# Stick-breaking attention pipeline: regrouped softplus activations on ScalarE and reordered cumulative-sum and value matmuls on TensorE

A Trainium2 kernel in raw Bass, reviewed for correctness before it was run.

## The reference

~~~python
import jax, jax.numpy as jnp
from jax import lax
import numpy as np
D_MODEL = 1024
BATCH = 1
SEQ = 1024
DEPTH = 1
MIX_WIDTH = D_MODEL
RET_WIDTH = MIX_WIDTH // 2
RET_HEADS = 4
RET_HEAD_DIM = RET_WIDTH // RET_HEADS
SB_WIDTH = MIX_WIDTH - RET_WIDTH
SB_HEADS = 8
SB_HEAD_DIM = SB_WIDTH // SB_HEADS
IN_PROJ_WIDTH = 4 * RET_WIDTH + 3 * SB_WIDTH
RET_CHUNK = 128
SB_BLOCK = 128
ROPE_BASE = 10000.0
N_EXPERTS = 32
TOP_K = 4
D_FF = D_MODEL
SWIGLU_LIMIT = 7.0
SWIGLU_ALPHA = 1.702
MOE_BLOCK = 128
EPS = 1e-6
kernel_name = "hymba_retention_stickbreaking_moe"
def rmsnorm(x, g):
    xf = x.astype(jnp.float32)
    y = xf * lax.rsqrt(jnp.mean(xf * xf, axis=-1, keepdims=True) + EPS)
    return (y * g.astype(jnp.float32)).astype(x.dtype)
def rotary(x, pos):
    half = x.shape[-1] // 2
    inv_freq = ROPE_BASE ** (-jnp.arange(half, dtype=jnp.float32) / half)
    ang = pos.astype(jnp.float32)[:, None] * inv_freq[None, :]
    cos = jnp.cos(ang)[None, :, None, :]
    sin = jnp.sin(ang)[None, :, None, :]
    xf = x.astype(jnp.float32)
    x1, x2 = xf[..., :half], xf[..., half:]
    out = jnp.concatenate([x1 * cos - x2 * sin, x1 * sin + x2 * cos], axis=-1)
    return out.astype(x.dtype)
def retention_chunkwise(q, k, v):
    b, s, h, d = q.shape
    nc = s // RET_CHUNK
    log_gamma = jnp.log(1.0 - 2.0 ** (-5.0 - jnp.arange(h, dtype=jnp.float32)))
    idx = jnp.arange(RET_CHUNK, dtype=jnp.float32)
    diff = idx[:, None] - idx[None, :]
    intra = jnp.where(diff >= 0, jnp.exp(log_gamma[:, None, None] * jnp.maximum(diff, 0.0)), 0.0)
    q_decay = jnp.exp(log_gamma[:, None] * (idx + 1.0))
    k_decay = jnp.exp(log_gamma[:, None] * (RET_CHUNK - 1.0 - idx))
    chunk_decay = jnp.exp(log_gamma * RET_CHUNK)
    def to_chunks(t):
        return t.astype(jnp.float32).reshape(b, nc, RET_CHUNK, h, d).transpose(1, 0, 3, 2, 4)
    qc, kc, vc = to_chunks(q), to_chunks(k) * (d ** -0.5), to_chunks(v)
    def step(state, inp):
        qi, ki, vi = inp
        scores = jnp.einsum('bhnd,bhmd->bhnm', qi, ki) * intra[None]
        inner = jnp.einsum('bhnm,bhme->bhne', scores, vi)
        cross = jnp.einsum('bhnd,bhde->bhne', qi, state) * q_decay[None, :, :, None]
        new_state = state * chunk_decay[None, :, None, None] + jnp.einsum(
            'bhmd,bhme->bhde', ki * k_decay[None, :, :, None], vi)
        return new_state, inner + cross
    init = jnp.zeros((b, h, d, d), jnp.float32)
    _, out = lax.scan(step, init, (qc, kc, vc))
    return out.transpose(1, 0, 3, 2, 4).reshape(b, s, h, d).astype(q.dtype)
def stick_breaking_attention(q, k, v):
    b, s, h, d = q.shape
    nb = s // SB_BLOCK
    q_blocks = q.reshape(b, nb, SB_BLOCK, h, d).transpose(1, 0, 3, 2, 4)
    kt = k.transpose(0, 2, 1, 3)
    vt = v.transpose(0, 2, 1, 3)
    key_pos = jnp.arange(s)
    scale = d ** -0.5
    def block(args):
        q_blk, start = args
        z = jnp.einsum('bhqd,bhkd->bhqk', q_blk, kt).astype(jnp.float32) * scale
        q_pos = start + jnp.arange(SB_BLOCK)
        causal = key_pos[None, :] < q_pos[:, None]
        log_one_minus = jnp.where(causal, jax.nn.log_sigmoid(-z), 0.0)
        log_remaining = lax.cumsum(log_one_minus, axis=3, reverse=True) - log_one_minus
        weights = jnp.where(causal, jnp.exp(jax.nn.log_sigmoid(z) + log_remaining), 0.0)
        return jnp.einsum('bhqk,bhkd->bhqd', weights.astype(vt.dtype), vt)
    out = lax.map(block, (q_blocks, jnp.arange(nb) * SB_BLOCK))
    return out.transpose(1, 0, 3, 2, 4).reshape(b, s, h, d)
def hybrid_mixer(x, norm_g, w_in, ret_norm_g, sb_q_norm_g, sb_k_norm_g, w_out):
    b, s, _ = x.shape
    hx = rmsnorm(x, norm_g)
    proj = hx @ w_in
    splits = [RET_WIDTH * i for i in range(1, 5)] + [4 * RET_WIDTH + SB_WIDTH * i for i in range(1, 3)]
    rq, rk, rv, rg, sq, sk, sv = jnp.split(proj, splits, axis=-1)
    pos = jnp.arange(s)
    rq = rotary(rq.reshape(b, s, RET_HEADS, RET_HEAD_DIM), pos)
    rk = rotary(rk.reshape(b, s, RET_HEADS, RET_HEAD_DIM), pos)
    rv = rv.reshape(b, s, RET_HEADS, RET_HEAD_DIM)
    ret = rmsnorm(retention_chunkwise(rq, rk, rv), ret_norm_g)
    ret = ret.reshape(b, s, RET_WIDTH) * jax.nn.silu(rg)
    sq = rmsnorm(sq.reshape(b, s, SB_HEADS, SB_HEAD_DIM), sb_q_norm_g)
    sk = rmsnorm(sk.reshape(b, s, SB_HEADS, SB_HEAD_DIM), sb_k_norm_g)
    sv = sv.reshape(b, s, SB_HEADS, SB_HEAD_DIM)
    sb = stick_breaking_attention(sq, sk, sv).reshape(b, s, SB_WIDTH)
    mixed = jnp.concatenate([ret, sb.astype(ret.dtype)], axis=-1)
    return mixed @ w_out
def moe_ffn(x, norm_g, w_router, b_router, w_gate_up, b_gate_up, w_down, b_down):
    b, s, d = x.shape
    t = b * s
    xf = rmsnorm(x, norm_g).reshape(t, d)
    logits = (xf @ w_router + b_router).astype(jnp.float32)
    top_logits, top_idx = lax.top_k(logits, TOP_K)
    top_w = jax.nn.softmax(top_logits, axis=-1)
    n_assign = t * TOP_K
    flat_e = top_idx.reshape(-1)
    flat_tok = jnp.arange(n_assign, dtype=jnp.int32) // TOP_K
    flat_w = top_w.reshape(-1)
    order = jnp.argsort(flat_e, stable=True)
    sorted_e = flat_e[order]
    counts = jnp.bincount(flat_e, length=N_EXPERTS)
    starts = jnp.cumsum(counts) - counts
    padded = (counts + MOE_BLOCK - 1) // MOE_BLOCK * MOE_BLOCK
    padded_end = jnp.cumsum(padded)
    padded_start = padded_end - padded
    dest = padded_start[sorted_e] + jnp.arange(n_assign, dtype=jnp.int32) - starts[sorted_e]
    n_pad = n_assign + N_EXPERTS * MOE_BLOCK
    n_blocks = n_pad // MOE_BLOCK
    slot_tok = jnp.zeros((n_pad,), jnp.int32).at[dest].set(flat_tok[order])
    slot_w = jnp.zeros((n_pad,), jnp.float32).at[dest].set(flat_w[order])
    block_expert = jnp.minimum(
        jnp.searchsorted(padded_end, jnp.arange(n_blocks) * MOE_BLOCK, side='right'), N_EXPERTS - 1)
    x_slots = xf[slot_tok].reshape(n_blocks, MOE_BLOCK, d)
    def expert_block(args):
        xb, e = args
        gu = xb @ w_gate_up[e] + b_gate_up[e]
        gate = jnp.minimum(gu[:, 0::2], SWIGLU_LIMIT)
        up = jnp.clip(gu[:, 1::2], -SWIGLU_LIMIT, SWIGLU_LIMIT)
        hidden = (up + 1.0) * gate * jax.nn.sigmoid(SWIGLU_ALPHA * gate)
        return hidden @ w_down[e] + b_down[e]
    y_slots = lax.map(expert_block, (x_slots, block_expert)).reshape(n_pad, d)
    y = jax.ops.segment_sum(y_slots * slot_w[:, None].astype(y_slots.dtype), slot_tok, num_segments=t)
    return y.reshape(b, s, d).astype(x.dtype)
def setup_inputs(seed: int = 0) -> dict:
    key = jax.random.key(seed)
    ks = jax.random.split(key, 16)
    f32 = jnp.float32
    nrm = lambda k, shape, scale: jax.random.normal(k, shape, f32) * scale
    return {
        "x": nrm(ks[0], (BATCH, SEQ, D_MODEL), 1.0),
        "attn_norm_g": 1.0 + nrm(ks[1], (DEPTH, D_MODEL), 0.02),
        "w_in": nrm(ks[2], (DEPTH, D_MODEL, IN_PROJ_WIDTH), D_MODEL ** -0.5),
        "ret_norm_g": 1.0 + nrm(ks[3], (DEPTH, RET_HEADS, RET_HEAD_DIM), 0.02),
        "sb_q_norm_g": 1.0 + nrm(ks[4], (DEPTH, SB_HEAD_DIM), 0.02),
        "sb_k_norm_g": 1.0 + nrm(ks[5], (DEPTH, SB_HEAD_DIM), 0.02),
        "w_out": nrm(ks[6], (DEPTH, MIX_WIDTH, D_MODEL), MIX_WIDTH ** -0.5),
        "ffn_norm_g": 1.0 + nrm(ks[7], (DEPTH, D_MODEL), 0.02),
        "w_router": nrm(ks[8], (DEPTH, D_MODEL, N_EXPERTS), D_MODEL ** -0.5),
        "b_router": nrm(ks[9], (DEPTH, N_EXPERTS), 0.01),
        "w_gate_up": nrm(ks[10], (DEPTH, N_EXPERTS, D_MODEL, 2 * D_FF), D_MODEL ** -0.5),
        "b_gate_up": nrm(ks[11], (DEPTH, N_EXPERTS, 2 * D_FF), 0.02),
        "w_down": nrm(ks[12], (DEPTH, N_EXPERTS, D_FF, D_MODEL), D_FF ** -0.5),
        "b_down": nrm(ks[13], (DEPTH, N_EXPERTS, D_MODEL), 0.02),
    }
def reference(x, attn_norm_g, w_in, ret_norm_g, sb_q_norm_g, sb_k_norm_g, w_out,
              ffn_norm_g, w_router, b_router, w_gate_up, b_gate_up, w_down, b_down):
    for l in range(DEPTH):
        x = x + hybrid_mixer(x, attn_norm_g[l], w_in[l], ret_norm_g[l], sb_q_norm_g[l],
                             sb_k_norm_g[l], w_out[l])
        x = x + moe_ffn(x, ffn_norm_g[l], w_router[l], b_router[l], w_gate_up[l],
                        b_gate_up[l], w_down[l], b_down[l])
    return x
_drawn_inputs = setup_inputs
def setup_inputs(seed=0):
    import zlib
    import numpy as np
    out = dict(_drawn_inputs(seed))
    spreads = {}
    factors = {'sb_q_norm_g': 3.553,
     'sb_k_norm_g': 3.606,
     'b_gate_up': 5.857,
     'b_down': 6.631,
     'ret_norm_g': 3.289,
     'b_router': 3.039}
    for name, (base, spread) in spreads.items():
        noise = np.random.default_rng([zlib.crc32(name.encode()), seed]).standard_normal(out[name].shape)
        drawn = base * np.exp(spread * noise) if base else spread * noise
        out[name] = __import__('jax').numpy.asarray(drawn.astype(out[name].dtype))
    for name, factor in factors.items():
        out[name] = (out[name] * factor).astype(out[name].dtype)
    return out
~~~

## The kernel before

This version passed the check below.

Parts that the change does not touch are left out, as marked.

~~~python
from contextlib import ExitStack
import numpy as np
import concourse.bass as bass
from concourse import mybir
F32 = mybir.dt.float32
U32 = mybir.dt.uint32
I32 = mybir.dt.int32
BF16 = mybir.dt.bfloat16
F32R = mybir.dt.float32r
ALU = mybir.AluOpType
ACT = mybir.ActivationFunctionType
X = mybir.AxisListType.X
P = 128
S = 1024
D = 1024
NT = S // P
KD = D // P
RH = 4
SH = 8
HD = 64
NIN = 3584
CH = 512
SL = 256
HT = NT // 2
NE = 32
CAP = 168
HC = CAP // 2
TOPK = 4
NB1 = -(-S // CAP) - 1
NX = TOPK * S // CAP + 1
NI = NE + NX
WIDTHS = (128, 136, 144, 152, 160)
IT_STEPS = 18
EPS = 1e-6
BIG = 1.0e30
GLIM = 7.0
GALPHA = 1.702
C_ID, C_NU, C_NO, C_MB, C_BO, C_LS, C_ON, C_CA = (P * i for i in range(8))
C_IO = 8 * P
C_I32 = C_IO + CAP
C_TID = C_I32 + NE
C_TIL = C_TID + NT
C_GV = C_TIL + NT
C_GO = C_GV + NT * RH
C_TH = C_GO + NT * RH
C_IX = C_TH + NB1
C_N = C_IX + NX
V_AG, V_FG, V_RG, V_SQ, V_SK, V_N = 0, 8, 16, 20, 21, 22
# ... lines 49 to 76 left out
def layer(nc, x, attn_norm_g, w_in, ret_norm_g, sb_q_norm_g, sb_k_norm_g, w_out, ffn_norm_g,
          w_router, b_router, w_gate_up, b_gate_up, w_down, b_down, consts, rope, out):
    with ExitStack() as ctx:
        ctx.enter_context(nc.allow_non_contiguous_dma(reason="small vectors"))
        ctx.enter_context(nc.allow_low_precision(reason="sums of zeros and ones, exact in bfloat16"))
        def sb(name, shape, dt=F32):
            return ctx.enter_context(nc.sbuf_tensor(name, shape, dt))
        def sem(name):
            return ctx.enter_context(nc.semaphore(name))
        with nc.sbuf_tensor("ring_r", [P, 24576], F32R) as ring_r, nc.sbuf_tensor("hx_r", [P, 8192], F32R) as hx_r, \
                nc.sbuf_tensor("mix_r", [P, 8192], F32R) as mix_r, nc.sbuf_tensor("work_r", [P, 9728], F32R) as work_r:
# ... lines 88 to 94 left out
        bank = [ctx.enter_context(nc.psum_tensor(f"bank{i}", [P, 512], F32)) for i in range(8)]
        xn_dram = nc.dram_tensor("xn_scratch", [S, D], F32, kind="Internal").ap()
        ident = cst[:, C_ID:C_ID + P]
        neg_upper = cst[:, C_NU:C_NU + P]
        neg_ones = cst[:, C_NO:C_NO + P]
        mask_bias = cst[:, C_MB:C_MB + P]
        block_ones = cst[:, C_BO:C_BO + P]
# ... lines 102 to 147 left out
        wgt = region(work, 3072, 3, CH)
        sp_hi = region(work_r, 4608, 3, CH)
        sp_lo = region(work_r, 6144, 3, CH)
        neg_upper_r = region(ring_r, 0, P)
        ident_r = region(ring_r, 128, P)
        mask_r = region(ring_r, 256, P)
        k_st = [region(ring_r, at, 2, S) for at in (7168, 1024)]
        q_st = [region(ring_r, at + 2 * S, 2, S) for at in (7168, 1024)]
        q_low = [region(ring_r, at + 4 * S, S) for at in (7168, 1024)]
        later = region(work, 7680, 2, 2, CH)
        x_re = region(work, 0, 2, D)
        x2 = region(work, 2048, 2, D)
# ... lines 160 to 232 left out
        z_zero = sem("z_zero")
        z_later = sem("z_later")
        z_cum = sem("z_cum")
        z_w = sem("z_w")
        z_pv = sem("z_pv")
# ... lines 238 to 285 left out
        T_CHUNKS = (0, 1, 3, 4, 5)
        NSLAB = 2 * 7 * CH // SL
# ... lines 288 to 292 left out
        NG = len(groups)
        end_of = {u["slab"]: g + 1 for g, u in enumerate(groups)}
        SPLIT = {g: u["slab"] + 1 for g, u in enumerate(groups)
                 if u["slab"] + 1 < NSLAB and u["s"] == (0 if u["c"] in T_CHUNKS else 1)}
        QK = [g for g, u in enumerate(groups) if u["c"] in (4, 5)]
        NORM = {g: HT + g for g in range(HT)}
        TURN = {g + 1: HT + g for g in range(HT)}
        RSTEP = {NG // 2 * th + g: (th, t) for th in range(2) for t, g in enumerate((21, 23, 25, 27, 30, 33))}
        def chunk_at(th, t):
            return HT * th + t if 0 <= t < HT else None
        units, chains = [], []
        for pair in range(SH // 2):
            for th in (1, 0):
                top = 4 * th + 3
                chains += [(2 * pair, th), (2 * pair + 1, th)]
                for b in range(top, -1, -1):
                    t0 = max(b * P, th * CH)
                    for par in range(2):
                        units.append(dict(h=2 * pair + par, th=th, b=b, par=par, t0=t0, o0=t0 - th * CH,
                                          diag=b * P >= th * CH, first=b == top, last=b == 0,
                                          step=top - b, chain=len(chains) - 2 + par))
        NU = len(units)
        PAIR = NU // (SH // 2)
# ... lines 316 to 366 left out
        def _(sp_eng):
# ... lines 368 to 395 left out
            e.dma_start(wo, w_out[0].rearrange("(k p) n -> p k n", p=P)).then_inc(wo_in, 16)
            e.wait_ge(z_pv, NU)
            for c in range(4):
                e.dma_start(gu_ring[:, :, c * 512:(c + 1) * 512], gu_r[0, c]).then_inc(gu_in[c], 16)
# ... lines 400 to 421 left out
        def _(e):
# ... lines 423 to 435 left out
            e.wait_ge(prj_free, NG)
            for n, u in enumerate(units):
                lt = later[:, u["par"]]
                rng = slice(u["o0"], CH)
                if u["first"]:
                    if u["chain"] >= 2:
                        last = [m for m, w in enumerate(units) if w["chain"] == u["chain"] - 2][-1]
                        e.wait_ge(z_cum, last + 1)
                        e.wait_ge(z_later, last + 1)
                    e.memset(lt, 0.0).then_inc(z_zero, 1)
                    e.wait_ge(z_zero, u["chain"] + 1)
                elif n >= 2:
                    e.wait_ge(z_later, n - 1)
                    e.wait_ge(z_cum, n - 1)
                e.wait_ge(z_sp, n + 1)
                k = u["step"]
                e.tensor_tensor(lt[:, (k + 1) % 2, rng], lt[:, k % 2, rng], sp[:, n % 3, rng], ALU.add)\
                    .then_inc(z_later, 1)
            def gather():
                for h in range(2):
# ... lines 456 to 494 left out
        def _(e):
            e.dma_start(cst[:, :], consts).then_inc(const_in, 16)
            def square(i):
                e.wait_ge(xt_in[i % HT], 16 * (i // HT + 1))
                if i:
                    e.wait_ge(a_sq, i)
                e.activation(square_dump, x_in[i % HT], ACT.Square, accum_out=ssq[:, i:i + 1]).then_inc(a_sq, 1)
                e.wait_ge(a_ms, i + 1)
                e.activation(ms[:, i:i + 1], ms[:, i:i + 1], ACT.Sqrt).then_inc(a_root, 1)
            def upper_slab(j):
                e.wait_ge(win_in[j % 2], 16 * (j // 2 + 1))
                e.activation(w_hi[j % 2], w_raw[j % 2], ACT.Copy).then_inc(ws_hi, 1)
            def upper_tokens(th):
                e.wait_ge(a_hx, NT * (th + 1))
                if th:
                    e.wait_ge(prj, NG // 2)
                for k in range(0, KD, 2):
                    e.activation(x_hi[:, k:k + 2], x_raw[:, k:k + 2], ACT.Copy).then_inc(xs_hi, 1)
            for i in range(HT):
                square(i)
            upper_slab(0)
            upper_tokens(0)
            for g, u in enumerate(groups):
                th, c = u["th"], u["c"]
                if g == NG // 2:
                    upper_tokens(1)
                if c == 3:
                    e.wait_ge(prj, g + 1)
                    if u["row"] >= 2:
                        e.wait_ge(prj_free, g - 1)
                    else:
                        e.wait_ge(rope_ok, 2 * RH * (th + 1))
                    e.activation(prj_tmp[:, g % 2], bank[g % 3][:, :], ACT.Sigmoid).then_inc(gate_sig, 1)
                if g in QK:
                    q = QK.index(g)
                    if q % 8 == 0:
                        e.preload_act_table_set("natural_log_exp_and_others")
                    e.wait_ge(prj, g + 1)
                    if q % 8 >= 2:
                        e.wait_ge(qk_sum, q - 1)
                    else:
                        e.wait_ge(prj_free, NG // 2 * th + 20)
                    e.activation(prj_tmp[:, q % 2], bank[g % 3][:, :], ACT.Square).then_inc(qk_sq, 1)
                if g - 1 in QK:
                    q = QK.index(g - 1)
                    e.wait_ge(qk_sum, q + 1)
                    if q:
                        e.wait_ge(prj_free, QK[q - 1] + 1)
                    if q == 0:
                        e.wait_ge(eps_ok, 1)
                    e.activation(prj_std, bank[3][:, :], ACT.Ln, scale=1.0 / HD, bias=eps).then_inc(qk_ln, 1)
                    e.wait_ge(qk_ln, q + 1)
                    e.activation(prj_std, prj_std, ACT.Exp, scale=-0.5).then_inc(qk_inv, 1)
                if g in SPLIT:
                    upper_slab(SPLIT[g])
                if g in NORM:
                    square(NORM[g])
                if g in RSTEP:
                    th, t = RSTEP[g]
                    c = chunk_at(th, t - 1)
                    if c is not None:
                        e.wait_ge(r_acc, c + 1)
                        e.activation(state, bank[7][:, :], ACT.Copy).then_inc(r_state, 1)
                        e.wait_ge(r_o, c + 1)
                        if c:
                            e.wait_ge(r_ms, c)
                        e.activation(o_sq, o_buf[:, c % 2], ACT.Square).then_inc(r_osq, 1)
                        e.wait_ge(r_ms, c + 1)
                        if c >= 2:
                            e.wait_ge(r_norm, c - 1)
                        e.activation(ret_ss[:, 2 + c % 2, :], ret_ss[:, c % 2, :], ACT.Ln, scale=1.0 / P,
                                     bias=eps).then_inc(r_ln, 1)
                        e.wait_ge(r_ln, c + 1)
                        e.activation(ret_ss[:, 2 + c % 2, :], ret_ss[:, 2 + c % 2, :], ACT.Exp, scale=-0.5)\
                            .then_inc(r_inv, 1)
                    c = chunk_at(th, t)
                    if c is not None:
                        e.wait_ge(r_ktr, c + 1)
                        if c >= 2:
                            e.wait_ge(r_acc, c - 1)
                        e.activation(k_tok[:, c % 2], bank[4][:, :], ACT.Copy).then_inc(r_k, 1)
            def magnitude(n):
                rng = slice(units[n]["o0"], CH)
                e.wait_ge(z_ok, n + 1)
                if n >= 3:
                    e.wait_ge(z_sp, n - 2)
                e.activation(soft[:, n % 3, rng], bank[n % 4][:, rng], ACT.Abs).then_inc(z_abs, 1)
            def exponential(n):
                rng = slice(units[n]["o0"], CH)
                e.wait_ge(z_abs, n + 1)
                e.activation(soft[:, n % 3, rng], soft[:, n % 3, rng], ACT.Exp, scale=-1.0).then_inc(z_exp, 1)
            def logarithm(n):
                rng = slice(units[n]["o0"], CH)
                e.wait_ge(z_exp, n + 1)
                e.activation(soft[:, n % 3, rng], soft[:, n % 3, rng], ACT.Ln, bias=1.0).then_inc(z_ln, 1)
            def weights(n):
                u = units[n]
                rng = slice(u["o0"], CH)
                e.wait_ge(z_cum, n + 1)
                if n >= 3:
                    e.wait_ge(z_pv, n - 2)
                e.activation(wgt[:, n % 3, rng], bank[n % 4][:, rng], ACT.Exp).then_inc(z_w, 1)
            e.wait_ge(r_mix, NT)
            e.preload_act_table_set("natural_log_exp_and_others")
            magnitude(0)
            for n in range(NU + 2):
                if n < NU:
                    exponential(n)
                if n + 1 < NU:
                    magnitude(n + 1)
                if n < NU:
                    logarithm(n)
                if n >= 2:
                    weights(n - 2)
            e.wait_ge(z_pv, NU)
            e.wait_ge(z_lo, NU)
            e.wait_ge(z_later, NU)
            for i in range(2):
                e.dma_start(x_re[:, i], xr[i]).then_inc(xr_in[i], 16)
            for i in range(NT):
                e.wait_ge(e_x2, 2 * i + 2)
                if i + 2 < NT:
                    e.dma_start(x_re[:, i % 2], xr[i + 2]).then_inc(xr_in[i % 2], 16)
                if i:
                    e.wait_ge(e_sq, i)
                e.activation(e_dump, x2[:, i % 2], ACT.Square, accum_out=ssq2[:, i:i + 1]).then_inc(e_sq, 1)
                e.wait_ge(e_ms, i + 1)
                e.activation(ms2[:, i:i + 1], ms2[:, i:i + 1], ACT.Sqrt).then_inc(e_root, 1)
                e.wait_ge(e_inv, i + 1)
                if i >= 2:
                    e.wait_ge(e_tr, 2 * (i - 1))
                    e.wait_ge(e_st[i % 2], 32 * (i // 2))
                e.activation(xn2[:, i % 2], x2[:, i % 2], ACT.Copy, scale=rstd2[:, i:i + 1]).then_inc(e_norm, 1)
            e.wait_ge(f_step, 1)
            e.activation(f_w, f_w, ACT.Exp).then_inc(f_exp, 1)
            e.wait_ge(e_log, NT)
            e.wait_ge(e_st[0], 128)
            e.wait_ge(e_st[1], 128)
            e.dma_start(b_rows[:, 0:2048], b_gate_up[0]).then_inc(bias_in, 16)
            def weigh_rows(n):
                e.wait_ge(sc_done, n * 32 + 16)
                for h in range(2):
                    for q in range(2):
                        m = 2 * h + q
                        e.wait_ge(m_ytr, n * 4 + (m + 1))
                        e.activation(yo[:, h, q * 512:(q + 1) * 512], bank[4 + m][0:HC, :], ACT.Copy,
                                     scale=w_sc[:, h:h + 1]).then_inc(m_yo, 1)
            def block_act(n):
                for f in range(KD):
                    e.wait_ge(m_gate, n * 8 + (f + 1))
                    e.wait_ge(m_gs, n * 8 + (f + 1))
                    e.activation(sg[:, f % 2], g1[:, f % 2], ACT.Sigmoid, scale=GALPHA).then_inc(m_sig, 1)
                    if f == 0:
                        weigh_rows(n)
            with e.Fori(0, NE) as n:
                block_act(n)
            more = e.value_load(it_i[0:1, 1, NI - 1:NI], min_val=0, max_val=NX - 1)
            with e.If(more > 0):
                with e.Fori(NE, more + NE) as n:
                    block_act(n)
            weigh_rows(more + NE)
        @block.tensor
        def _(e):
            def turn_tile(i):
                e.wait_ge(a_norm, i + 1)
                for hf in range(2):
                    m = 2 * i + hf
                    if m >= 4:
                        e.wait_ge(a_hx, m - 3)
                    for q in range(4):
                        mm = e.transpose(bank[4 + m % 4][:, q * P:(q + 1) * P],
                                         x_norm[i % 2][:, (4 * hf + q) * P:(4 * hf + q + 1) * P], ident)
                    mm.then_inc(a_tr, 1)
            e.wait_ge(const_in, 16)
            turn_tile(0)
            e.wait_ge(vec_in, 16 * 7)
            e.transpose(bank[3][:, 0:V_N], vec_rows, cst[0:V_N, C_ID:C_ID + V_N]).then_inc(vec_tr, 1)
            def project(g):
                u = groups[g]
                b = u["slab"] % 2
                e.wait_ge(ws_lo, u["slab"] + 1)
                if g >= 3:
                    e.wait_ge(prj_free, g - 2)
                for k in range(KD):
                    if g in (0, NG // 2) and k % 2 == 0:
                        e.wait_ge(xs_lo, 4 * u["th"] + k // 2 + 1)
                    for xs, ws in ((x_hi, w_hi), (x_lo, w_hi), (x_hi, w_lo)):
                        if u["c"] in T_CHUNKS:
                            dst, lhs, rhs = bank[g % 3][:, :], ws[b][:, k, u["s"] * P:(u["s"] + 1) * P], xs[:, k, :]
                        else:
                            dst, lhs, rhs = bank[g % 3][:, 0:SL], xs[:, k, u["s"] * P:(u["s"] + 1) * P], ws[b][:, k, :]
                        mm = e.matmul(dst, lhs, rhs, start=k == 0 and (xs is x_hi and ws is w_hi),
                                      stop=k == KD - 1 and ws is w_lo)
                mm.then_inc(prj, 1)
            def head_sums(q):
                e.wait_ge(qk_sq, q + 1)
                if q:
                    e.wait_ge(qk_ln, q)
                e.matmul(bank[3][:, :], block_ones, prj_tmp[:, q % 2], start=True, stop=True).then_inc(qk_sum, 1)
            def retention(th, t):
                c = chunk_at(th, t - 2)
                if c is not None:
                    e.wait_ge(r_norm, c + 1)
                    e.wait_ge(r_k, HT * th + min(t, HT))
                    for h in range(RH):
                        mm = e.transpose(bank[4][:, h * P:(h + 1) * P], o_buf[:, c % 2, h * P:(h + 1) * P], ident)
                    mm.then_inc(r_tr, 1)
                c = chunk_at(th, t - 1)
                if c is not None:
                    i = c % HT
                    e.wait_ge(r_mask, c + 1)
                    e.wait_ge(r_k, c + 1)
                    if c:
                        e.wait_ge(r_o, c)
                        e.wait_ge(r_state, c)
                    for h in range(RH):
                        o = bank[6][:, h * P:(h + 1) * P]
                        mm = e.matmul(o, s_msk[:, c % 2, h * P:(h + 1) * P], rv[:, i, h * P:(h + 1) * P],
                                      start=True, stop=c == 0)
                        if c:
                            mm = e.matmul(o, rqT[:, h, i * P:(i + 1) * P], state[:, h * P:(h + 1) * P],
                                          start=False, stop=True)
                    mm.then_inc(r_out, 1)
                    for h in range(RH):
                        mm = e.matmul(bank[7][:, h * P:(h + 1) * P], k_tok[:, c % 2, h * P:(h + 1) * P],
                                      rv[:, i, h * P:(h + 1) * P], start=c == 0 and h == 0, stop=True,
                                      skip_group_check=True)
                    mm.then_inc(r_acc, 1)
                c = chunk_at(th, t)
                if c is not None:
                    if t == 0:
                        e.wait_ge(rope_ok, 2 * RH * (th + 1))
                        e.wait_ge(prj_free, NG // 2 * th + 16)
                    if c:
                        e.wait_ge(r_mask, c)
                    for h in range(RH):
                        mm = e.matmul(bank[5][:, h * P:(h + 1) * P], rkT[:, h, t * P:(t + 1) * P],
                                      rqT[:, h, t * P:(t + 1) * P], start=True, stop=True)
                    mm.then_inc(r_score, 1)
                    back = HT * th + max(0, t - 1)
                    if back:
                        e.wait_ge(r_mix, back)
                    if c:
                        e.wait_ge(r_k, c)
                    if th == 0 and t == 0:
                        e.wait_ge(a_hx, 2 * NT)
                    for h in range(RH):
                        mm = e.transpose(bank[4][:, h * P:(h + 1) * P], rkT[:, h, t * P:(t + 1) * P], ident)
                    mm.then_inc(r_ktr, 1)
            for i in range(1, HT):
                turn_tile(i)
            for g in range(NG):
                project(g)
                if g - 1 in QK:
                    head_sums(QK.index(g - 1))
                if g in TURN:
                    turn_tile(TURN[g])
                if g in RSTEP:
                    retention(*RSTEP[g])
            def score_unit(n):
                u = units[n]
                pr = slice(HD * (u["h"] % 2), HD * (u["h"] % 2) + HD)
                if n >= 4:
                    e.wait_ge(z_w, n - 3)
                b, par = u["h"] // 2 % 2, u["par"]
                e.wait_ge(z_st, 10 * (u["h"] // 2 + 1))
                keys, queries = slice(u["b"] * P, (u["b"] + 1) * P), slice(u["t0"], (u["th"] + 1) * CH)
                e.matmul(bank[n % 4][:, u["o0"]:CH], k_st[b][:, par, keys], q_st[b][:, par, queries],
                         start=True, stop=False, skip_group_check=True)
                mm = e.matmul(bank[n % 4][:, u["o0"]:CH], k_st[b][pr, par, keys], q_low[b][pr, queries],
                              start=False, stop=False, skip_group_check=True)
                if u["diag"]:
                    mm = e.matmul(bank[n % 4][:, u["o0"]:u["o0"] + P], ident_r, mask_r, start=False,
                                  stop=False, skip_group_check=True)
                mm.then_inc(z_ok, 1)
            def cumulate(n):
                u = units[n]
                e.wait_ge(z_hi, n + 1)
                e.matmul(bank[n % 4][:, u["o0"]:CH], neg_upper_r, sp_hi[:, n % 3, u["o0"]:CH], start=False,
                         stop=False, skip_group_check=True)
                e.wait_ge(z_lo, n + 1)
                mm = e.matmul(bank[n % 4][:, u["o0"]:CH], neg_upper_r, sp_lo[:, n % 3, u["o0"]:CH], start=False,
                              stop=u["first"], skip_group_check=True)
                if not u["first"]:
                    e.wait_ge(z_later, n - 1)
                    mm = e.matmul(bank[n % 4][:, u["o0"]:CH], neg_ones, later[:, u["par"], u["step"] % 2, u["o0"]:CH],
                                  start=False, stop=True, skip_group_check=True)
                mm.then_inc(z_cum, 1)
            def values(n):
                u = units[n]
                pr = slice(HD * (u["h"] % 2), HD * (u["h"] % 2) + HD)
                e.wait_ge(z_w, n + 1)
                if u["first"] and u["chain"] >= 4:
                    e.wait_ge(z_out, u["chain"] - 3)
                e.matmul(bank[4 + u["chain"] % 4][pr, u["o0"]:CH], sv[:, u["b"], u["h"] * HD:(u["h"] + 1) * HD],
                         wgt[:, n % 3, u["o0"]:CH], start=u["first"], stop=u["last"],
                         skip_group_check=True).then_inc(z_pv, 1)
            e.wait_ge(prj_free, NG)
            e.wait_ge(r_mix, NT)
            e.wait_ge(r_state, NT)
            e.wait_ge(z_const, 3)
            for n in range(-2, NU + 2):
                if 0 <= n + 2 < NU:
                    score_unit(n + 2)
                if 0 <= n < NU:
                    cumulate(n)
                if n >= 2:
                    values(n - 2)
            e.wait_ge(wo_in, 16)
            e.wait_ge(z_out, 16)
            e.wait_ge(rt_in, 32)
            def out_proj(i):
                for nh in range(2):
                    g = 2 * i + nh
                    if g >= 4:
                        e.wait_ge(e_x2, g - 3)
                    for k in range(KD):
                        mm = e.matmul(bank[g % 4][:, :], mixT[:, k, i * P:(i + 1) * P],
                                      wo[:, k, nh * CH:(nh + 1) * CH], start=k == 0, stop=k == KD - 1)
                    mm.then_inc(e_prj, 1)
            def turn(i):
                e.wait_ge(e_norm, i + 1)
                for hf in range(2):
                    if i:
                        e.wait_ge(e_xf, 2 * i - 1 + hf)
                    for q in range(4):
                        k = 4 * hf + q
                        mm = e.transpose(bank[4 + hf][:, q * P:(q + 1) * P], xn2[:, i % 2, k * P:(k + 1) * P], ident)
                    mm.then_inc(e_tr, 1)
            def route(i):
                e.wait_ge(e_xf, 2 * i + 2)
                if i:
                    e.wait_ge(e_logb, 6 * i - 5)
                for k in range(KD):
                    mm = e.matmul(bank[6][:, 0:NE], xfT[:, i % 2, k, :], wr[:, k, :], start=k == 0, stop=k == KD - 1)
                mm.then_inc(e_log, 1)
            for i in range(NT + 2):
                if i < NT:
                    out_proj(i)
                if 1 <= i <= NT:
                    turn(i - 1)
                if 2 <= i:
                    route(i - 2)
            e.wait_ge(b_ok, 2)
            e.wait_ge(e_logb, 6 * NT)
            e.matmul(bank[2][:, 0:NT * NE], before_b, f_m.rearrange("p i e -> p (i e)"), start=True, stop=False,
                     skip_group_check=True)
            for j in range(NT - 1):
                n = NT - 1 - j
                mm = e.matmul(bank[2][:, (j + 1) * NE:NT * NE].rearrange("p (i e) -> p i e", e=NE), ones_b,
                              f_m[:, j:j + 1, :].to_broadcast([P, n, NE]), start=False, stop=j == NT - 2,
                              skip_group_check=True)
            for j in range(NT):
                mm = e.matmul(bank[3][:, 0:NE], ones_b, f_m[:, j, :], start=j == 0, stop=j == NT - 1)
            mm.then_inc(f_rank, 1)
            def token_list():
                for h in range(2):
                    for i in range(NT):
                        mm = e.matmul(bank[7][0:HC, 5 * h:5 * h + 5], hot[:, i, h * HC:(h + 1) * HC], tw_s[:, i, :],
                                      start=i == 0, stop=i == NT - 1)
                mm.then_inc(l_sum, 1)
            def turn_tokens():
                for k in range(KD):
                    for h in range(2):
                        at = (k % 3) * CAP + h * HC
                        mm = e.transpose(bank[4 + k // 3][:, at:at + HC], xg[:, h, k * P:(k + 1) * P],
                                         cst[0:HC, C_ID:C_ID + HC])
                    if k in (2, 5, 7):
                        mm.then_inc(g_tr, 1)
            e.wait_ge(l_hot, 1)
            token_list()
            e.wait_ge(bias_in, 16)
            e.wait_ge(sc_done, 16)
            e.wait_ge(e_x2, 16)
            for j in range(24):
                if j < 16:
                    src = b_rows[:, (j % 8) * 256 + j // 8:(j % 8) * 256 + 256:2]
                else:
                    src = b_rows[:, 2048 + (j - 16) * P:2048 + (j - 15) * P]
                mm = e.transpose(bank[j // 12][:, (j % 12) * NE:(j % 12 + 1) * NE], src, cst[0:NE, C_ID:C_ID + NE])
            mm.then_inc(bias_tr, 1)
            e.wait_ge(bias_ok, 3)
            e.wait_ge(g_in, 32)
            turn_tokens()
            def turn_rows(n):
                e.wait_ge(m_y, n * 8 + 2)
                e.wait_ge(l_ok, n + 1)
                for h in range(2):
# ... lines 883 to 929 left out
            def block_pe(n):
                tokens = e.value_load(it_i[0:1, 1, bass.ds(n, 1)], min_val=-S, max_val=S)
                def choose(widths):
                    if not widths:
                        block_matmuls(n, CAP)
                        return
# ... lines 936 to 949 left out
        def _(e):
# ... lines 951 to 995 left out
            def retention(th, t):
                c = chunk_at(th, t - 1)
                if c is not None:
                    e.wait_ge(r_out, c + 1)
                    if c >= 2:
# ... lines 1001 to 1004 left out
                c = chunk_at(th, t)
                if c is not None:
                    e.wait_ge(r_score, c + 1)
                    if c >= 2:
# ... lines 1009 to 1012 left out
                c = chunk_at(th, t - 2)
                if c is not None:
                    e.wait_ge(r_tr, c + 1)
                    dst = mixT[:, 0:RH, c * P:(c + 1) * P]
                    e.tensor_tensor(dst, bank[4][:, :].rearrange("p (h n) -> p h n", h=RH), dst,
                                    ALU.mult).then_inc(r_mix, 1)
                c = chunk_at(th, t - 1)
                if c is not None:
                    e.wait_ge(r_osq, c + 1)
                    if c >= 2:
                        e.wait_ge(r_ln, c - 1)
                    e.tensor_reduce(ret_ss[:, c % 2, :], o_sq.rearrange("p (h n) -> p h n", h=RH), X, ALU.add).then_inc(r_ms, 1)
            def pair_step(p, j):
                b = p % 2
                q, k, low = sqT[:, p, :], skT[:, p, :], q_low[b]
                ks, qs = k_st[b], q_st[b]
                one, two = slice(0, HD), slice(HD, P)
                dst, src, upper = (
                    (ks[one, 0], k[one], None), (ks[two, 1], k[two], None),
# ... lines 1032 to 1092 left out
            def softplus(n):
                u = units[n]
                rng = slice(u["o0"], CH)
                e.wait_ge(z_ln, n + 1)
                if n >= 3:
                    e.wait_ge(z_lo, n - 2)
                    e.wait_ge(z_later, n - 2)
                e.scalar_tensor_tensor(sp[:, n % 3, rng], bank[n % 4][:, rng], 0.0, soft[:, n % 3, rng],
                                       ALU.max, ALU.add).then_inc(z_sp, 1)
            def chain_out(n):
                u = units[n]
                pr = slice(HD * (u["h"] % 2), HD * (u["h"] % 2) + HD)
                e.wait_ge(z_pv, n + 1)
                e.tensor_copy(mixT[pr, RH + u["h"] // 2, u["th"] * CH:(u["th"] + 1) * CH],
                              bank[4 + u["chain"] % 4][pr, :]).then_inc(z_out, 1)
            def parts(n):
                rng = slice(units[n]["o0"], CH)
                e.wait_ge(z_sp, n + 1)
                if n >= 3:
                    e.wait_ge(z_cum, n - 2)
                e.tensor_copy(sp_hi[:, n % 3, rng], sp[:, n % 3, rng]).then_inc(z_hi, 1)
                e.wait_ge(z_hi, n + 1)
                e.tensor_tensor(sp_lo[:, n % 3, rng], sp[:, n % 3, rng], sp_hi[:, n % 3, rng].bitcast(F32),
                                ALU.subtract).then_inc(z_lo, 1)
            e.tensor_copy(neg_upper_r, neg_upper).then_inc(z_const, 1)
            e.tensor_copy(ident_r, ident).then_inc(z_const, 1)
            e.tensor_copy(mask_r, mask_bias).then_inc(z_const, 1)
            for n in range(NU + 4):
                if n < NU:
                    softplus(n)
                    parts(n)
                    p, j = n // PAIR + 1, n % PAIR - 3
                    if p < SH // 2 and 0 <= j < 20 and j % 2 == 0:
                        if j == 0 and p >= 2:
                            e.wait_ge(z_ok, PAIR * (p - 1))
                        pair_step(p, j // 2)
                if n >= 4 and units[n - 4]["last"]:
                    chain_out(n - 4)
            e.wait_ge(z_later, NU)
            def residual(i):
                e.wait_ge(xr_in[i % 2], 16 * (i // 2 + 1))
# ... lines 1134 to 1178 left out
            count = [0]
            def step(ins):
                count[0] += 1
                ins.then_inc(f_step, 1)
                e.wait_ge(f_step, count[0])
            wide = [P, NT, 4, NE]
            e.wait_ge(e_logb, 6 * NT)
            step(e.tensor_tensor(f_w, top_v[:, :, 0:4], top_v[:, :, 0:1].to_broadcast([P, NT, 4]), ALU.subtract))
            e.wait_ge(f_exp, 1)
            step(e.tensor_reduce(f_s, f_w, X, ALU.add))
            step(e.reciprocal(f_s, f_s))
            step(e.tensor_tensor(f_w, f_w, f_s.unsqueeze(2).to_broadcast([P, NT, 4]), ALU.mult))
            step(e.tensor_tensor(f_b, f_a, f_w.unsqueeze(3).to_broadcast(wide), ALU.mult))
            three = [P, NT, NE]
            step(e.tensor_reduce(f_t, f_b.rearrange("p i k e -> p i e k"), X, ALU.add))
            step(e.tensor_copy(twx[:, :, 0:NE, 0], f_t))
            step(e.tensor_tensor(f_t, f_t, twx[:, :, 0:NE, 0], ALU.subtract))
            step(e.tensor_copy(twx[:, :, 0:NE, 1], f_t))
            step(e.tensor_tensor(f_t, f_t, twx[:, :, 0:NE, 1], ALU.subtract))
            step(e.tensor_copy(twx[:, :, 0:NE, 2], f_t))
            step(e.memset(twx[:, :, NE, :], 0.0))
            e.wait_ge(f_rank, 1)
            step(e.tensor_copy(f_r, bank[2][:, 0:NT * NE].rearrange("p (i e) -> p i e", e=NE)))
            step(e.tensor_tensor(f_c, bank[3][:, 0:NE].unsqueeze(1).to_broadcast(three),
                                 tok_id.unsqueeze(2).to_broadcast(three), ALU.add))
            step(e.scalar_tensor_tensor(f_c, f_r, -2.0, f_c, ALU.mult, ALU.add))
            step(e.tensor_scalar(f_n, f_m, -1.0, 1.0, ALU.mult, ALU.add))
            step(e.tensor_tensor(f_c, f_c, f_n, ALU.mult))
            step(e.tensor_tensor(pos[:, :, 0:NE], f_r, f_c, ALU.add))
            step(e.tensor_copy(pos[:, :, NE:NE + 1], tok_id.unsqueeze(2)))
            def list_hot(n, x_e):
                e.tensor_scalar(pos_s, pos[:, :, bass.ds(x_e, 1)].rearrange("p i o -> p (i o)"), it_base[:, bass.ds(n, 1)],
# ... lines 1211 to 1327 left out
_INS = ["x", "attn_norm_g", "w_in", "ret_norm_g", "sb_q_norm_g", "sb_k_norm_g", "w_out", "ffn_norm_g",
        "w_router", "b_router", "w_gate_up", "b_gate_up", "w_down", "b_down"]
def kernel(**inputs):
    import concourse.bacc as bacc
    from concourse.bass_utils import run_bass_kernel_spmd
    nc = bacc.Bacc("TRN2", target_bir_lowering=False, num_devices=1)
    arrays = {f"in_{name}": np.ascontiguousarray(inputs[name]) for name in _INS}
    arrays["in_consts"], arrays["in_rope"] = constants()
    args = [nc.dram_tensor(n, a.shape, mybir.dt.from_np(a.dtype), kind="ExternalInput").ap() for n, a in arrays.items()]
    args.append(nc.dram_tensor("out_x", (1, S, D), F32, kind="ExternalOutput").ap())
# ... lines 1338 to 1341 left out
~~~

## The change

The change simplifies the software pipeline of the stick-breaking section. ScalarE now runs Abs, Exp and Ln of one unit back to back in `soft_plus(n)`, followed by `weights(n - 2)`. TensorE runs `values(n - 2)` before `cumulate(n)`. Inside `cumulate`, the carry matmul of `neg_ones` with `later` goes first, because its operand is ready long before the hi and lo parts of the current softplus. That should fill time TensorE otherwise spends waiting on `z_hi` and leave a shorter tail before `z_cum`.

~~~diff
--- before.py
+++ after.py
@@ -572,20 +572,17 @@
                         e.wait_ge(r_ktr, c + 1)
                         if c >= 2:
                             e.wait_ge(r_acc, c - 1)
                         e.activation(k_tok[:, c % 2], bank[4][:, :], ACT.Copy).then_inc(r_k, 1)
-            def magnitude(n):
-                rng = slice(units[n]["o0"], CH)
+            def soft_plus(n):
+                u = units[n]
+                rng = slice(u["o0"], CH)
                 e.wait_ge(z_ok, n + 1)
                 if n >= 3:
                     e.wait_ge(z_sp, n - 2)
                 e.activation(soft[:, n % 3, rng], bank[n % 4][:, rng], ACT.Abs).then_inc(z_abs, 1)
-            def exponential(n):
-                rng = slice(units[n]["o0"], CH)
                 e.wait_ge(z_abs, n + 1)
                 e.activation(soft[:, n % 3, rng], soft[:, n % 3, rng], ACT.Exp, scale=-1.0).then_inc(z_exp, 1)
-            def logarithm(n):
-                rng = slice(units[n]["o0"], CH)
                 e.wait_ge(z_exp, n + 1)
                 e.activation(soft[:, n % 3, rng], soft[:, n % 3, rng], ACT.Ln, bias=1.0).then_inc(z_ln, 1)
             def weights(n):
                 u = units[n]
@@ -595,16 +592,11 @@
                     e.wait_ge(z_pv, n - 2)
                 e.activation(wgt[:, n % 3, rng], bank[n % 4][:, rng], ACT.Exp).then_inc(z_w, 1)
             e.wait_ge(r_mix, NT)
             e.preload_act_table_set("natural_log_exp_and_others")
-            magnitude(0)
             for n in range(NU + 2):
                 if n < NU:
-                    exponential(n)
-                if n + 1 < NU:
-                    magnitude(n + 1)
-                if n < NU:
-                    logarithm(n)
+                    soft_plus(n)
                 if n >= 2:
                     weights(n - 2)
             e.wait_ge(z_pv, NU)
             e.wait_ge(z_lo, NU)
@@ -768,19 +760,19 @@
                                   stop=False, skip_group_check=True)
                 mm.then_inc(z_ok, 1)
             def cumulate(n):
                 u = units[n]
+                cols = slice(u["o0"], CH)
+                if not u["first"]:
+                    e.wait_ge(z_later, n - 1)
+                    e.matmul(bank[n % 4][:, cols], neg_ones, later[:, u["par"], u["step"] % 2, cols],
+                             start=False, stop=False, skip_group_check=True)
                 e.wait_ge(z_hi, n + 1)
-                e.matmul(bank[n % 4][:, u["o0"]:CH], neg_upper_r, sp_hi[:, n % 3, u["o0"]:CH], start=False,
+                e.matmul(bank[n % 4][:, cols], neg_upper_r, sp_hi[:, n % 3, cols], start=False,
                          stop=False, skip_group_check=True)
                 e.wait_ge(z_lo, n + 1)
-                mm = e.matmul(bank[n % 4][:, u["o0"]:CH], neg_upper_r, sp_lo[:, n % 3, u["o0"]:CH], start=False,
-                              stop=u["first"], skip_group_check=True)
-                if not u["first"]:
-                    e.wait_ge(z_later, n - 1)
-                    mm = e.matmul(bank[n % 4][:, u["o0"]:CH], neg_ones, later[:, u["par"], u["step"] % 2, u["o0"]:CH],
-                                  start=False, stop=True, skip_group_check=True)
-                mm.then_inc(z_cum, 1)
+                e.matmul(bank[n % 4][:, cols], neg_upper_r, sp_lo[:, n % 3, cols], start=False,
+                         stop=True, skip_group_check=True).then_inc(z_cum, 1)
             def values(n):
                 u = units[n]
                 pr = slice(HD * (u["h"] % 2), HD * (u["h"] % 2) + HD)
                 e.wait_ge(z_w, n + 1)
@@ -795,12 +787,12 @@
             e.wait_ge(z_const, 3)
             for n in range(-2, NU + 2):
                 if 0 <= n + 2 < NU:
                     score_unit(n + 2)
+                if n >= 2:
+                    values(n - 2)
                 if 0 <= n < NU:
                     cumulate(n)
-                if n >= 2:
-                    values(n - 2)
             e.wait_ge(wo_in, 16)
             e.wait_ge(z_out, 16)
             e.wait_ge(rt_in, 32)
             def out_proj(i):
~~~

## The check

The check is the build for the chip, then a run in the instruction-level simulator with its race detector on. The run must end, and the outputs must be finite and agree with the reference within bounds. The ways it can end:

A. it passes
B. a data race: two accesses to the same memory (SBUF, PSUM or DRAM) that nothing orders, a PSUM bank conflict among them
C. a semaphore race: a wait that different increments can meet, or an increment or clear that is not ordered with a wait and can change what the wait sees
D. deadlock or hang: instructions wait on each other for ever, whether the build finds the cycle, the simulator stops, or the run times out
E. NaN or inf turns up in an output or on the way
F. wrong values: finite, but they differ from the reference by more than the check allows
G. a read of memory that was never written or still holds another tile's data, or an access out of bounds
H. the build refuses the kernel: no space, an operand or instruction that the hardware rules do not allow, or a check of the builder such as low-precision accumulation
I. the chip stops the program with an error

## The review, before the run

**Bank `bank[n % 4]`, highest risk.** Its accesses for unit n are:
- TensorE `score_unit(n)` writes z.
- ScalarE Abs reads z.
- VectorE `softplus(n)` reads z through `scalar_tensor_tensor(sp[...], bank[n % 4][:, rng], 0.0, soft[...], ALU.max, ALU.add)`.
- TensorE `cumulate(n)` adds into it.
- ScalarE `weights(n)` reads the total.

Both z readers must finish before the first accumulating matmul.

Before the change, that first matmul sat behind `e.wait_ge(z_hi, n + 1)`. `parts(n)` raises `z_hi` after waiting on `z_sp` n+1, so both reads were covered. Now, for a unit that is not first, the first write sits behind only `e.wait_ge(z_later, n - 1)`. That proves the GpSimd adds through unit n-2, hence `softplus(n - 2)`.

Other waits that could cover it:
- `values(n - 2)` now comes earlier and waits `z_w` n-1, so `weights(n - 2)` is done. ScalarE issues that after `soft_plus(n)`, whose Exp waits `z_abs` n+1. The Abs read is therefore ordered.
- `score_unit(n + 2)` waits `z_w` n-1, the same fact.
- `cumulate(n - 1)` waited `z_hi` and `z_lo` n, which proves VectorE only through `parts(n - 1)`.

None of these implies `z_sp` n+1. VectorE's `softplus(n)` starts on `z_ln` n+1, while ScalarE goes straight on to `weights(n - 2)`.

Concrete case n=2 (pair 0, th=1, b=6, step 1, not first): TensorE passes `z_w` ≥ 1 and `z_later` ≥ 1, then writes `bank[2]` with the carry. VectorE's `softplus(2)` needs `z_ln` ≥ 3 and may not have started. No semaphore edge runs from that read to this write.

There are 4·(16+8)=96 units in 16 chains, so 80 units have the exposure. VectorE also runs `pair_step` between units, which can delay it further. If the write wins, max(z,0) is taken of z plus the carry, which is wrong. The Trainium skill's page "PSUM — Partial Sum Buffer" also calls a TensorE write overlapping a VectorE read in one bank and quadrant a collision error.

**`later` double slot.** Unit n reads slot `step % 2`, written by GpSimd for unit n-2, so `z_later` n-1 is right. GpSimd overwrites a slot only after `z_cum` n-1, and `z_cum` is still raised on the last matmul of `cumulate`. Safe.

**`soft`, three slots.** Abs(n) waits `z_sp` n-2, so `softplus(n - 3)` has read the slot. The waits on `z_abs` and `z_exp` order the in-place chain. Safe.

**`wgt`, `sp_hi`, `sp_lo`.** `weights` waits `z_pv` n-2 and `parts` waits `z_cum` n-2, with unchanged meaning. Safe.

**Counts.** Each of `z_abs`, `z_exp`, `z_ln`, `z_cum`, `z_w` and `z_pv` still rises once per unit, 96 in all. No counter gains a second writer.

**Deadlock.** At iteration n TensorE needs `weights(n - 2)`. That needs `soft_plus(n)`, whose scores were issued two iterations earlier, and `cumulate(n - 2)`, already issued. `values` of a chain's first unit waits on `z_out` for a chain four back, which ended well before. The tails n=96 and 97 drain. No cycle.

**Accumulation flags.** `score_unit` still opens with `start=True`, and every later matmul uses `start=False` within the same columns. The last one has `stop=True`. Adding the carry earlier changes only rounding order. The ranges are the same `o0:CH`.

**Build.** Operands and dtypes of each matmul are unchanged.

The place deserving least trust is the carry matmul at the head of `cumulate`. It needs a wait on `z_sp` n+1, or must return behind `z_hi`.

A 4%, B 89%, C 1%, D 1%, E 1%, F 3%, G 0.5%, H 0.3%, I 0.2%

Forecast: B.

## The result

The version failed with a data race.

~~~text
PsumBankConflict: PSUM bank conflict (core 0): PE WRITE(bank2) and the earlier DVE READ(bank2) both use PSUM bank 2, partitions 0-31, and nothing orders them: the earlier instruction is DVE instruction #235 and engine PE is only synchronized with DVE instructions through #234. Two engines may not access one 2048-byte PSUM bank within the same 32-partition quadrant at the same time, reads included and whether or not their bytes overlap (here partitions 0-127 on DVE and 0-127 on PE): the bank is one single-ported RAM per partition and the hardware does not arbitrate. On trn2 the NEFF runs to completion and NRT reports TRAINIUM_NC_ERROR_TYPE_PSUM_COLLISION (NRT_EXEC_COMPLETED_WITH_ERR, code 1004), a colliding read can return corrupted data and a colliding Activation or DVE write is mostly dropped; measured for every pairing of a PE write, an Activation read or write and a DVE read or write in one block, clean across quadrants and across banks. Order the two with a semaphore wait, or put them on different banks. (neuron-cc's scheduler fences such pairs, in a pass concourse does not run; Tile serializes the accesses to each PSUM bank.)
Prior Instruction I-10719 : DVE TensorScalarPtr wait:S[z_ln]>=3 out=[dt.float32@work_set+2816:[[9728, 128], [1, 256]]] in=[dt.float32@bank2_set+256:[[512, 128], [1, 256]], 0, dt.float32@work_set+1280:[[9728, 128], [1, 256]]] op0=AluOpType.max reverse0=False op1=AluOpType.add reverse1=False apply_transpose=False is_tensor_scalar_addr=False is_scalar_tensor_tensor=True is_tensor_tensor_scan=False negate_second_output=False  update:S[z_sp]++1
Current Instruction I-4802 :  PE Matmult wait:S[z_later]>=1 out=[dt.float32@bank2_set+256:[[512, 128], [1, 256]]] in=[dt.float32@work_set+8448:[[9728, 128], [1, 256]], dt.float32@cst_set+256:[[1335, 128], [1, 128]]] start_tensor_calc=False stop_tensor_calc=False tile_size=(128, 128) tile_position=(0, 0) 
~~~

## The repair

A later version passed the same check. Against the failing version:

~~~diff
--- before.py
+++ after.py
@@ -757,18 +757,19 @@
                               start=False, stop=False, skip_group_check=True)
                 if u["diag"]:
                     mm = e.matmul(bank[n % 4][:, u["o0"]:u["o0"] + P], ident_r, mask_r, start=False,
                                   stop=False, skip_group_check=True)
                 mm.then_inc(z_ok, 1)
             def cumulate(n):
                 u = units[n]
                 cols = slice(u["o0"], CH)
                 if not u["first"]:
+                    e.wait_ge(z_sp, n + 1)
                     e.wait_ge(z_later, n - 1)
                     e.matmul(bank[n % 4][:, cols], neg_ones, later[:, u["par"], u["step"] % 2, cols],
                              start=False, stop=False, skip_group_check=True)
                 e.wait_ge(z_hi, n + 1)
                 e.matmul(bank[n % 4][:, cols], neg_upper_r, sp_hi[:, n % 3, cols], start=False,
                          stop=False, skip_group_check=True)
                 e.wait_ge(z_lo, n + 1)
                 e.matmul(bank[n % 4][:, cols], neg_upper_r, sp_lo[:, n % 3, cols], start=False,
                          stop=True, skip_group_check=True).then_inc(z_cum, 1)
~~~

## Why

**The fault.** The change moved the carry matmul to the head of `cumulate(n)`. It writes `bank[n % 4]`, and its only guard is `e.wait_ge(z_later, n - 1)`. VectorE still reads the scores of unit n from that bank in `softplus(n)`: `e.scalar_tensor_tensor(sp[:, n % 3, rng], bank[n % 4][:, rng], 0.0, soft[:, n % 3, rng],`.

`z_later` at n-1 shows that GpSimd has finished its adds through unit n-2, so `softplus(n - 2)` is done. It says nothing about `softplus(n)`. In the old order every matmul of `cumulate` stood behind `e.wait_ge(z_hi, n + 1)`. `parts(n)` raises that count after the read, so the old wait covered the bank as well as the operand `sp_hi`.

**The trip in the message.** Pair 0 starts with th=1, so units 0 and 1 are the two heads at b=7. Both are `first` and have no carry. Unit 2 is b=6, par 0, step 1, with t0 = 768 and o0 = 256.

- The PE matmul waits `S[z_later]>=1`, which is n-1 for n=2. It writes `bank2` from column 256, 256 columns wide.
- Its operand is at 8448 = 7680 + 512 + 256, which is `later[:, 0, 1, 256:]`.
- The DVE instruction waits `S[z_ln]>=3`, which is n+1 for n=2. It reads the same 256 columns of `bank2`.

So this is the first carry matmul in the program. Its bank read is DVE instruction #235, and PE is synchronized through #234. That fits `cumulate(1)`, whose `z_lo` wait covers the last instruction of `parts(1)`. `softplus(2)` follows that instruction directly, because no `pair_step` or `chain_out` falls between them.

No other TensorE wait helps. `score_unit(4)` and `values(0)` both need `z_w` 1, which shows that ScalarE has read unit 2 in its Abs. VectorE's read waits on `z_ln` and raises `z_sp`, and TensorE consults neither before the write.

**The repair.** `e.wait_ge(z_sp, n + 1)` is the whole of it. The read instruction itself raises `z_sp`; only `softplus` raises it in the lines shown, once per unit and in order. The count n+1 therefore means that this read is complete. This cures the fault, since a real edge now runs from the read to the write. Through `z_ln` it also covers Abs. The carry can still be issued before `z_hi` and `z_lo`, so part of the intended overlap remains.

It adds no cycle. `softplus(n)` depends on `score_unit(n)`, which TensorE issued two iterations earlier. First units need no such wait, because their first matmul in `cumulate` still stands behind `z_hi`.

**What has nothing to do with it.** The merged `soft_plus` on ScalarE, `values` ahead of `cumulate`, and the `stop` flag moved to the lo matmul all remain in the version that passed.

**Not settled.** The tool stopped at the first pair, so the other 79 non-first units are exposed by reading only. It lists the read as the earlier instruction and reports missing order. Whether the two accesses overlapped, or whether any output would have been wrong, is not shown. The speed gained or lost is not shown either.

## On a chip

Yes, whenever the two accesses overlap in time: the skill page "PSUM — Partial Sum Buffer" reports that a TensorE write meeting a VectorE read in one bank and quadrant raises `PSUM_COLLISION` (status 1004) and mostly gives the reader wrong data. By the code, a write that finishes before the read would also harm silently, since `ALU.max` would then see the score plus the carry. Whether chip timing would bring either case about is not shown.

## The review in hindsight

The review was right about the letter, the line and the trip. The deciding step was to list every reader of `bank[n % 4]` and ask which wait before the moved matmul covers each one. That separated ScalarE's Abs, ordered through `z_w` n-1, from VectorE's `softplus(n)`, ordered by nothing. It also saw that `cumulate(n - 1)` "proves VectorE only through `parts(n - 1)`", which agrees with the tool's "only synchronized with DVE instructions through #234".

The worked case n=2 with `z_later` ≥ 1 and `z_ln` ≥ 3 is the pair the tool printed, and the wait it asked for, `z_sp` n+1, is the one the repair added. No real flaw shows in the steps that the run tests.

## What to carry to other kernels

When an accumulating matmul is moved ahead of a wait, list everything that wait covered: a wait named for an operand, such as `z_hi` for `sp_hi`, may also be the only thing holding back a write to a PSUM bank that another engine still reads. For each reader of the destination bank, find a semaphore that this read or a later compute instruction on its engine raises, and check that the write waits for its count, directly or through a chain of waits. An operand that is ready early does not mean that the destination is free, and one reader being ordered (here Abs) says nothing of a reader on another engine.
